# A change to a kernel

A Trainium2 kernel in Tile. Each change is traced through the code before it is run; then its result is given, and at the end why.

## The inputs

From the reference program:

~~~python
D_MODEL = 1024
BATCH = 1
SEQ = 512
DEPTH = 1
HEAD_DIM = 64
NSA_HEADS = 8
NSA_KV_GROUPS = 2
NSA_CMP_BLOCK = 32
NSA_CMP_STRIDE = 16
NSA_CMP_HIDDEN = 128
NSA_SEL_BLOCK = 64
NSA_SEL_TOPK = 16
NSA_WINDOW = 512
WIN_QBLOCK = 128
NSA_QUERY_CHUNK = 32
MOBA_HEADS = 8
MOBA_BLOCK = 256
MOBA_TOPK = 3
MOBA_QUERY_CHUNK = 16
D_FF = 2816
PLE_DIM = 256
RMS_EPS = 1e-6
NEG_INF = -1e30
TINY = 1e-30
FORCE_SCORE = 1e9
NSA_WIDTH = NSA_HEADS * HEAD_DIM
NSA_KV_WIDTH = NSA_KV_GROUPS * HEAD_DIM
MOBA_WIDTH = MOBA_HEADS * HEAD_DIM
IN_SPLITS = (NSA_WIDTH,) + (NSA_KV_WIDTH,) * 6 + (3 * NSA_HEADS,) + (MOBA_WIDTH,) * 3 + (D_MODEL, D_MODEL)
IN_WIDTH = sum(IN_SPLITS)
kernel_name = "nsa_moba_macaron_hybrid"
_drawn_inputs = setup_inputs
def setup_inputs(seed: int = 0) -> dict:
    key = jax.random.key(seed)
    ks = iter(jax.random.split(key, 40))
    def nrm(shape, scale):
        return jax.random.normal(next(ks), shape, jnp.float32) * scale
    def gain(shape):
        return 1.0 + nrm(shape, 0.02)
    L, D, F = DEPTH, D_MODEL, D_FF
    cmp_in = NSA_CMP_BLOCK * HEAD_DIM
    return {
        "x": nrm((BATCH, SEQ, D), 1.0),
        "p": nrm((L, BATCH, SEQ, PLE_DIM), 1.0),
        "ffn1_norm": gain((L, D)),
        "ffn1_w1": nrm((L, D, F), D ** -0.5),
        "ffn1_w3": nrm((L, D, F), D ** -0.5),
        "ffn1_w2": nrm((L, F, D), F ** -0.5),
        "mix_norm": gain((L, D)),
        "w_in": nrm((L, D, IN_WIDTH), D ** -0.5),
        "cmp_pos_k": nrm((L, NSA_CMP_BLOCK, HEAD_DIM), 0.1),
        "cmp_w1_k": nrm((L, cmp_in, NSA_CMP_HIDDEN), cmp_in ** -0.5),
        "cmp_w2_k": nrm((L, NSA_CMP_HIDDEN, HEAD_DIM), NSA_CMP_HIDDEN ** -0.5),
        "cmp_pos_v": nrm((L, NSA_CMP_BLOCK, HEAD_DIM), 0.1),
        "cmp_w1_v": nrm((L, cmp_in, NSA_CMP_HIDDEN), cmp_in ** -0.5),
        "cmp_w2_v": nrm((L, NSA_CMP_HIDDEN, HEAD_DIM), NSA_CMP_HIDDEN ** -0.5),
        "w_up_nsa": nrm((L, NSA_WIDTH, D), NSA_WIDTH ** -0.5),
        "w_up_moba": nrm((L, MOBA_WIDTH, D), MOBA_WIDTH ** -0.5),
        "w_out": nrm((L, D, D), D ** -0.5),
        "ffn2_norm": gain((L, D)),
        "ffn2_w1": nrm((L, D, F), D ** -0.5),
        "ffn2_w3": nrm((L, D, F), D ** -0.5),
        "ffn2_w2": nrm((L, F, D), F ** -0.5),
        "ple_norm": gain((L, D)),
        "w_ple_gate": nrm((L, D, D), D ** -0.5),
        "w_ple": nrm((L, PLE_DIM, D), PLE_DIM ** -0.5),
        "final_norm": gain((D,)),
    }
def setup_inputs(seed=0):
    import zlib
    import numpy as np
    out = dict(_drawn_inputs(seed))
    spreads = {}
    factors = {'ffn1_norm': 6.888,
     'mix_norm': 7.796,
     'cmp_pos_k': 8.0,
     'cmp_pos_v': 28.592,
     'ffn2_norm': 8.0,
     'ple_norm': 64.0,
     'final_norm': 8.131,
     'w_ple_gate': 3.683}
    for name, (base, spread) in spreads.items():
        noise = np.random.default_rng([zlib.crc32(name.encode()), seed]).standard_normal(out[name].shape)
        drawn = base * np.exp(spread * noise) if base else spread * noise
        out[name] = jnp.asarray(drawn.astype(out[name].dtype))
    for name, factor in factors.items():
        out[name] = (out[name] * factor).astype(out[name].dtype)
    return out
~~~

## The kernel

This version passes the check below. Parts that the changes do not touch are left out, as marked.

~~~python
from contextlib import ExitStack
import concourse.bass as bass
import concourse.tile as tile
from concourse import mybir
from concourse.masks import make_identity
from concourse._compat import with_exitstack
F32 = mybir.dt.float32
F32R = mybir.dt.float32r
AF = mybir.ActivationFunctionType
ALU = mybir.AluOpType
AX = mybir.AxisListType
P = 128
S = 512
D = 1024
KD = D // P
FF = 2816
NF = FF // P
BIG = 1e30
EPS = 1e-6
NC_BLK = 31
PLAIN = {"a": 6, "b": 5}
class Weights:
    def __init__(self, nc, pools, units, ahead, split):
        self.nc, (self.raw, self.hl) = nc, pools
        self.units, self.ahead, self.nsplit = units, ahead, split
        self.loaded, self.parts, self.at = {}, {}, 0
        self.n_load = self.n_split = 0
        self.out_pool = None
        self.hi_on_pool = set()
        self.pieces = 2
        self.limit = len(units)
    def _load(self):
        u = self.n_load
        ap = self.units[u][1]
        t = self.raw.tile([P, 1024], F32, tag="raw", name=f"raw{u}")
        w = ap.shape[-1]
        if u >= self.pieces:
            self.nc.sync.dma_start(t[:, :w], ap)
        self.loaded[u] = (t, w)
        self.n_load += 1
    def load_piece(self, u, a, b):
        while self.n_load <= u:
            self._load()
        self.nc.sync.dma_start(self.loaded[u][0][:, a:b], self.units[u][1][:, a:b])
    def _split(self):
        u = self.n_split
        while self.n_load <= u:
            self._load()
        t, w = self.loaded.pop(u)
        nc = self.nc
        if len(self.units[u]) > 2:
            hl = self.out_pool.tile([P, 2, 1024], F32R, tag=f"whl{u}", name=f"whl{u}")
        else:
            hl = self.hl.tile([P, 2, 1024], F32R, tag="whl", name=f"whl{u}")
        src, hi, lo = t[:, :w], hl[:, 0, :w], hl[:, 1, :w]
        key = self.units[u][0]
        if key[0] == "wgate":
            both = hl.rearrange("p z c -> p (z c)")[:, :2 * w].rearrange("p (k z c) -> p z k c", z=2, c=24)
            src, hi, lo = src.rearrange("p (k c) -> p k c", c=24), both[:, 0], both[:, 1]
        early = key[0] == "win" and key[1] < 7
        if key[0] in self.hi_on_pool and not early:
            nc.gpsimd.tensor_scalar(hi, src, 1.0, 0.0, op0=ALU.mult, op1=ALU.add)
        else:
            nc.scalar.activation(hi, src, AF.Copy)
        nc.vector.tensor_sub(lo, src, hi.bitcast(F32))
        self.parts[u] = hl
        self.n_split += 1
    def split_piece(self, u, a, b, hl):
        t = self.loaded[u][0]
        self.nc.gpsimd.tensor_scalar(hl[:, 0, a:b], t[:, a:b], 1.0, 0.0, op0=ALU.mult, op1=ALU.add)
        self.nc.vector.tensor_sub(hl[:, 1, a:b], t[:, a:b], hl[:, 0, a:b].bitcast(F32))
    def skip(self, n):
        for u in range(n):
            self.loaded.pop(u)
        self.n_split = self.at = n
        self._split()
    def get(self, key):
        u = self.at
        assert self.units[u][0] == key, (self.units[u][0], key)
        n = len(self.units)
        while self.n_split <= min(u + self.nsplit, n - 1, self.limit):
            if len(self.units[self.n_split]) > 2 and self.out_pool is None:
                break
            self._split()
        while self.n_load <= min(u + self.ahead, n - 1):
            self._load()
        self.at += 1
        return self.parts.pop(u)
    def take(self, key):
        u = self.at
        assert self.units[u][0] == key and self.n_split == u, (self.units[u][0], key)
        while self.n_load <= min(u + 2, len(self.units) - 1):
            self._load()
        self.at = self.n_split = u + 1
        return self.loaded.pop(u)[0]
@with_exitstack
def tile_hybrid_layer(ctx: ExitStack, tc: tile.TileContext, io, out):
    nc = tc.nc
    PSUM = bass.MemoryType.PSUM
    act, dve, pool, pe = nc.scalar, nc.vector, nc.gpsimd, nc.tensor
    def sbuf(stack, name, bufs=1):
        return stack.enter_context(tc.tile_pool(name=name, bufs=bufs, reuse_waits="tile"))
    cst = sbuf(ctx, "cst")
    hp = sbuf(ctx, "hp")
    up = sbuf(ctx, "up")
    nrm = sbuf(ctx, "nrm", 2)
    wraw = sbuf(ctx, "wraw", 3)
    whl = sbuf(ctx, "whl", 3)
    ps = ctx.enter_context(tc.tile_pool(name="ps", bufs=2, space=PSUM))
    def bank(tag, name):
        return ps.tile([P, 512], F32, tag=tag, name=name, bufs={"s": 3, "po": 1}.get(tag, 2))
    units = []
    for f in range(NF):
        units += [(("w1a", f), io["w1a"][f])]
        if f < PLAIN["a"]:
            units += [(("w3a", f), io["w3a"][f])]
    W2 = [(0, 8), (8, 16), (16, 22)]
    for d in range(KD):
        units += [(("w2a", d, c), io["w2a"][d][:, a * P:b * P]) for c, (a, b) in enumerate(W2)]
    win = lambda t: (("win", t), io["win"][t])
    cw1 = lambda kv, c: (("cw1", kv, c), io["cw1"][kv][c])
    units += [win(0), win(1), (("wgate",), io["wgate"]), win(3), win(4)] + [cw1(0, 0), win(5), cw1(0, 1), win(6), cw1(1, 0), cw1(1, 1), win(7)]
    GA, GB = 23, 31
    n0, n1 = 3, 3
    W0 = [8, 9, 10] + [GA + x for x in range(n0)]
    W1 = [11, 12, 13] + [GA + n0 + x for x in range(n1)]
    W5 = [GA + x for x in range(n0 + n1, KD)]
    fill_order = W0 + W1 + list(range(14, 23)) + W5
    units += [win(t) for t in fill_order]
    for d2 in range(4):
        units += [win(GB + 2 * d2), win(GB + 2 * d2 + 1)]
        units += [(("un", d2), io["wun"][d2]), (("um", d2), io["wum"][d2])]
    units += [(("wo", d), io["wo"][d]) for d in range(KD)]
    for f in range(NF):
        units += [(("w1b", f), io["w1b"][f])]
        if f < PLAIN["b"]:
            units += [(("w3b", f), io["w3b"][f])]
    for d in range(KD):
        units += [(("w2b", d, c), io["w2b"][d][:, a * P:b * P]) for c, (a, b) in enumerate(W2)]
    units += [(("ple", k), io["wple"][k * P:(k + 1) * P, :]) for k in range(2)]
    units += [(("wpg", k), io["wpg"][k * P:(k + 1) * P, :], 1) for k in range(KD)]
    W = Weights(nc, (wraw, whl), units, 4, 2)
    h = [None] * KD
    warm = hp.tile([P, P], F32, tag="h7", name="warm")
    dve.memset(warm, 0.0)
    dummy = cst.tile([P, 1], F32, name="dummy")
    act.activation(dummy, warm[:, 0:1], AF.Copy)
    wb = bank("po", "warm")
    for _ in range(2):
        pe.matmul(wb, lhsT=warm, rhs=warm.unsqueeze(1).to_broadcast([P, 4, P]), start=True, stop=True)
    gain = cst.tile([P, 4, KD], F32, name="gain")
    act.dma_start(gain, io["gains"])
    W.hi_on_pool = {"win"}
    for k in range(KD):
        h[k] = hp.tile([P, S], F32, tag=f"h{k}", name=f"h{k}")
        nc.sync.dma_start(h[k], io["xT"][:, k, :])
        if k % 2 == 0:
            for u in range(2):
                W.load_piece(u, k * P, k * P + 256)
    ident = cst.tile([P, P], F32, name="ident")
    make_identity(nc, ident)
    ones = cst.tile([P, P], F32, name="ones")
    pool.memset(ones, 1.0)
    eps = cst.tile([P, 1], F32, name="eps")
    pool.memset(eps, EPS)
    uh, ul = [None] * KD, [None] * KD
    ssum, last_part = [None], [None]
    def scaled(d, n, squares=True):
        uh[d] = up.tile([P, S], F32R, tag=f"uh{d}", name=f"uh{n}_{d}")
        ul[d] = up.tile([P, S], F32R, tag=f"ul{d}", name=f"ul{n}_{d}")
        g = gain[:, n, d:d + 1]
        last_part[0] = act.activation(uh[d], h[d], AF.Identity, scale=g)
        dve.scalar_tensor_tensor(ul[d], h[d], g, uh[d].bitcast(F32), op0=ALU.mult, op1=ALU.subtract)
        if squares:
            add_squares(d, n)
    def add_squares(d, n):
        if d == 0:
            ssum[0] = nrm.tile([P, S], F32, tag="ssum", bufs=1, name=f"ssum{n}")
            act.activation(ssum[0], h[d], AF.Square)
        else:
            sq = nrm.tile([P, S], F32, tag="sq", name=f"sq{n}_{d}")
            act.activation(sq, h[d], AF.Square)
            dve.tensor_add(ssum[0], ssum[0], sq)
    def norm_rows(n):
        b = bank("t", f"nb{n}")
        for i in range(4):
            pe.matmul(b[:, 2 * i:2 * i + 2], lhsT=ssum[0][:, i * P:(i + 1) * P], rhs=ones[:, 0:2], start=True, stop=True)
        c = nrm.tile([P, 8], F32, tag="rc", bufs=1, name=f"rc{n}")
        act.activation(c, b[:, 0:8], AF.Sqrt, bias=eps, scale=1.0 / D)
        dve.reciprocal(c, c)
        rb = bank("t", f"rb{n}")
        for i in range(4):
            pe.transpose(rb[:, i * P:(i + 1) * P], c[:, 2 * i:2 * i + 1].to_broadcast([P, P]), ident)
        r = nrm.tile([P, S], F32, tag="R", bufs=1, name=f"R{n}")
        act.activation(r, rb, AF.Copy)
        return r
    last_mm = [None]
    def mm3(out_ap, w, ah, al, first, last):
        pe.matmul(out_ap, lhsT=w[:, 0], rhs=ah, start=first, stop=False)
        pe.matmul(out_ap, lhsT=w[:, 0], rhs=al, start=False, stop=False)
        last_mm[0] = pe.matmul(out_ap, lhsT=w[:, 1], rhs=ah, start=False, stop=last)
    def split2(hi, lo, src):
        act.activation(hi, src, AF.Copy)
        dve.tensor_sub(lo, src, hi.bitcast(F32))
    def ffn_seven(sfx, n, PLAIN, again, first=None):
        st = ExitStack()
        gp = sbuf(st, "g" + sfx)
        fp = sbuf(st, "fm" + sfx)
        sp = sbuf(st, "cw" + sfx, 2)
        tp = sbuf(st, "ft" + sfx, 2)
        w1, w3 = io["w1" + sfx], io["w3" + sfx]
        ghl = [None] * NF
        gf = [None] * NF
        H = S // 2
        Q = D // 2
        def parts(t, src):
            act.activation(t[:, 0], src, AF.Copy)
            dve.tensor_sub(t[:, 1], src, t[:, 0].bitcast(F32))
        def gate(f, b1, b3):
            t1 = tp.tile([P, S], F32, tag="t1", name=f"t1{sfx}{f}")
            dve.tensor_mul(t1, b1, R)
            act.activation(t1, t1, AF.Silu)
            if f < PLAIN - 1:
                t3 = tp.tile([P, S], F32, tag="t3", name=f"t3{sfx}{f}")
            else:
                t3 = gf[f] = home(f)
            dve.tensor_mul(t3, b3, R)
            dve.tensor_mul(t3, t3, t1)
            if f < PLAIN - 1:
                ghl[f] = gp.tile([P, 2, S], F32R, tag=f"g{f}", name=f"g{sfx}{f}")
                parts(ghl[f], t3)
        def home(f):
            j = f - (PLAIN - 1)
            if j < 2 * KD:
                return up.tile([P, S], F32, tag=("uh", "ul")[j // KD] + str(j % KD), name=f"gf{sfx}{f}")
            return hp.tile([P, S], F32, tag=f"h{j - 2 * KD}", name=f"gf{sfx}{f}")
        lo_, hi_ = slice(0, H), slice(H, S)
        f11, f13, f2, f42 = [], [], [], []
        form = {
            "b11": lambda k, z: f11[k][:, z],
            "t1": lambda k, z: f13[k][:, z, lo_],
            "t3": lambda k, z: f13[k][:, z, hi_],
            "b21": lambda k, z: f2[k][:, z, lo_],
            "b22": lambda k, z: f2[k][:, z, hi_],
            "t4": lambda k, z: f42[k][:, z, lo_],
            "t2": lambda k, z: f42[k][:, z, hi_],
        }
        def form_tiles():
            t = fp.tile([P, 4, 2, H], F32R, tag="fa", name="f11")
            f11.extend(t[:, k] for k in range(4))
            for to, c in ((f13, "b"), (f2, "c"), (f42, "d")):
                for x in range(2):
                    t = fp.tile([P, 2, 2, S], F32R, tag=f"f{c}{x}", name=f"f{c}{x}")
                    to.extend(t[:, k] for k in range(2))
        def normal(d):
            dve.scalar_tensor_tensor(h[d], h[d], gain[:, n - 1, d:d + 1], R, op0=ALU.mult, op1=ALU.mult)
        def forms(k):
            if not f11:
                form_tiles()
            a, b = h[k], h[k + 4]
            parts(f11[k], a[:, lo_])
            parts(f2[k], b)
            dve.tensor_sub(a[:, lo_], a[:, lo_], a[:, hi_])
            dve.tensor_sub(a[:, hi_], a[:, hi_], b[:, hi_])
            dve.scalar_tensor_tensor(b[:, hi_], a[:, lo_], -1.0, b[:, hi_], op0=ALU.mult, op1=ALU.subtract)
            dve.tensor_add(b[:, lo_], b[:, lo_], b[:, hi_])
            parts(f13[k], a)
            parts(f42[k], b)
        raw1, raws, sums, s2h, A, B, L, x1, u2, c1, c2, ba, bb, bd = ({} for _ in range(14))
        def load_sums(f):
            if f >= NF:
                return
            t = sums[f] = sp.tile([P, 2, Q], F32, tag="s13", name=f"s13{f}")
            nc.sync.dma_start(t[:, 0], w1[f][:, 0:Q])
            nc.sync.dma_start(t[:, 1], w3[f][:, Q:D])
            pool.dma_start(t, w3[f][:, 0:Q].unsqueeze(1).to_broadcast([P, 2, Q]), accum_op=ALU.add)
        def load_last(f):
            if f >= NF:
                return
            t = raws[f] = sp.tile([P, 2, Q], F32, tag="lr", name=f"lr{f}")
            nc.sync.dma_start(t[:, 1], w3[f][:, Q:D])
        def prep_s2(f):
            t = hp.tile([P, Q], F32, tag=f"h{6 + f % 2}", name=f"s2{f}")
            dve.tensor_add(t, sums[f][:, 1], raw1[f][:, 0:Q])
            s2h[f] = sp.tile([P, 2, Q], F32R, tag="s2h", name=f"s2h{f}")
            act.activation(s2h[f][:, 0], t, AF.Copy)
            dve.tensor_add(raws[f][:, 0], t, raw1[f][:, Q:D])
            dve.tensor_sub(s2h[f][:, 1], t, s2h[f][:, 0].bitcast(F32))
        def high(to, f, src, name):
            t = to[f] = W.hl.tile([P, 2, 1024], F32R, tag="whl", name=f"{name}{f}")
            act.activation(t[:, 0], src, AF.Copy)
        def low(t, src):
            dve.tensor_sub(t[:, 1], src, t[:, 0].bitcast(F32))
        def flat(t):
            return t.rearrange("p a c -> p (a c)")
        def prod(b, w, c0, kind, first):
            fm = form[kind]
            for k in range(4):
                c = slice(c0 + k * P, c0 + (k + 1) * P)
                for wz, z in ((0, 0), (0, 1), (1, 0)):
                    pe.matmul(b, lhsT=w[:, wz, c], rhs=fm(k, z), start=(first and k == 0 and wz + z == 0),
                              stop=(k == 3 and wz == 1), skip_group_check=not first)
        def finish_t(f):
            t = hp.tile([P, H], F32, tag="h5", name=f"t{f}")
            dve.tensor_add(t, bb[f], x1[f])
            c2[f] = tp.tile([P, S], F32, tag="t3", name=f"c2{f}")
            dve.tensor_sub(c2[f][:, hi_], bd[f], t)
        def finish_c12(f):
            dve.tensor_add(c1[f][:, hi_], bb[f], x1[f])
            act.activation(c1[f][:, hi_], c1[f][:, hi_], AF.Silu)
        def finish_c21(f):
            dve.tensor_sub(c2[f][:, lo_], bd[f], u2[f])
            gf[f] = home(f)
            dve.tensor_mul(gf[f], c2[f], c1[f])
        late = iter(range(PLAIN - 1, NF))
        def convert(m, pool_, tag):
            for x in range(m):
                f = next(late, None)
                if f is None:
                    return
                if x == 0:
                    t = pool_.tile([P, m, 2, S], F32R, tag=tag, name=f"g{sfx}{tag}")
                ghl[f] = t[:, x]
                parts(ghl[f], gf[f])
        def up_first(b1, b3):
            ws = [fp.tile([P, 2, 1024], F32R, tag=t, name=f"whl{u}") for u, t in enumerate(("fa", "fb0"))]
            odd = sp.tile([P, S], F32, tag="s2h", name="odd")
            ssum[0] = nrm.tile([P, S], F32, tag="ssum", bufs=1, name="ssum0")
            sqs = []
            with tc.manual_schedule():
                for k in range(KD):
                    if k % 2 == 0:
                        W.split_piece(0, k * P, k * P + 256, ws[0])
                    scaled(k, first, False)
                    if k % 2 == 0:
                        W.split_piece(1, k * P, k * P + 256, ws[1])
                    c = slice(k * P, (k + 1) * P)
                    for b, w in zip((b1, b3), ws):
                        mm3(b, w[:, :, c], uh[k], ul[k], k == 0, k == KD - 1)
                    if k % 2 == 0:
                        sq2 = sp.tile([P, 2, S], F32, tag=("s13", "lr")[k // 4], name=f"sq0_{k}")
                    act.activation(sq2[:, k % 2], h[k], AF.Square)
                    sqs.append(sq2[:, k % 2])
                    if k == 5:
                        pool.tensor_add(odd, sqs[1], sqs[3])
                act.activation(dummy, eps, AF.Sqrt)
                pool.tensor_add(odd, odd, sqs[5])
                pool.tensor_add(odd, odd, sqs[7])
                W.skip(2)
                for k in range(2, KD, 2):
                    dve.tensor_add(ssum[0], sqs[0] if k == 2 else ssum[0], sqs[k])
                W._split()
                dve.tensor_add(ssum[0], ssum[0], odd)
        W.limit = W.at + 2 * PLAIN - 1
        last = R = None
        todo = [lambda d=d: normal(d) for d in (0, 4, 1, 5, 2, 6, 3, 7)], *([lambda k=k: forms(k)] for k in range(4))
        todo = list(todo)
        for f in range(PLAIN):
            b1, b3 = bank("mm", f"p1{sfx}{f}"), bank("s", f"p3{sfx}{f}")
            if first is not None and f == 0:
                up_first(b1, b3)
            else:
                for b, key in ((b1, "w1"), (b3, "w3")):
                    w = W.get((key + sfx, f))
                    for k in range(KD):
                        c = slice(k * P, (k + 1) * P)
                        mm3(b, w[:, :, c], uh[k], ul[k], k == 0, k == KD - 1)
                    if R is None:
                        with tc.issue_after(last_mm[0].ins):
                            R = norm_rows(sfx)
            if last is not None:
                gate(*last)
            last = (f, b1, b3)
            if R is not None and todo:
                for x in todo.pop(0):
                    x()
            if f == PLAIN - 2:
                for x in range(2):
                    load_sums(PLAIN + x)
                    load_last(PLAIN + x)
        raw1[PLAIN] = W.take(("w1" + sfx, PLAIN))
        high(A, PLAIN, raw1[PLAIN], "wa")
        low(A[PLAIN], raw1[PLAIN])
        prep_s2(PLAIN)
        gate(*last)
        with tc.manual_schedule():
            for f in range(PLAIN, NF + 1):
                now, old, end = f < NF, f > PLAIN, f == NF - 1
                if now:
                    ba[f] = bank("mm", f"pa{sfx}{f}")[:, :H]
                    prod(ba[f], A[f], 0, "b11", True)
                if old and now:
                    finish_t(f - 1)
                    low(L[f - 1], flat(raws[f - 1]))
                    load_last(f + 1)
                if now:
                    high(B, f, flat(sums[f]), "wb")
                    low(B[f], flat(sums[f]))
                    load_sums(f + 2)
                    xu = hp.tile([P, 2, H], F32, tag=f"h{3 + f % 2}", name=f"xu{f}")
                    x1[f], u2[f] = xu[:, 0], xu[:, 1]
                    act.activation(x1[f], ba[f], AF.Copy)
                    bb[f] = bank("s", f"pb{sfx}{f}")[:, :H]
                    prod(bb[f], s2h[f], 0, "t2", True)
                    prod(ba[f], A[f], Q, "b21", False)
                    dve.tensor_add(u2[f], bb[f], x1[f])
                if old:
                    prod(bb[f - 1], L[f - 1], 0, "b22", False)
                if now:
                    c1[f] = tp.tile([P, S], F32, tag="t1", name=f"c1{f}")
                    act.activation(c1[f][:, lo_], ba[f], AF.Silu)
                    if end:
                        high(L, f, flat(raws[f]), "wl")
                        low(L[f], flat(raws[f]))
                        convert(1, sp, "s13")
                    else:
                        raw1[f + 1] = W.take(("w1" + sfx, f + 1))
                        high(A, f + 1, raw1[f + 1], "wa")
                        low(A[f + 1], raw1[f + 1])
                    bd[f] = bank("t", f"pd{sfx}{f}")[:, :H]
                    prod(bd[f], B[f], 0, "t3", True)
                    if end:
                        prod(bb[f], B[f], Q, "t1", False)
                if old:
                    finish_c12(f - 1)
                if end:
                    finish_t(f)
                elif now:
                    prep_s2(f + 1)
                if old:
                    prod(bd[f - 1], L[f - 1], Q, "t4", False)
                if now and not end:
                    prod(bb[f], B[f], Q, "t1", False)
                if old:
                    finish_c21(f - 1)
                if end:
                    W.limit = len(W.units)
                    W._split()
                    convert(1, sp, "s13")
                    convert(1, sp, "lr")
                    convert(2, fp, "fa")
                elif now:
                    high(L, f, flat(raws[f]), "wl")
            W._split()
            convert(2, fp, "fb0")
            convert(2, fp, "fb1")
            W._split()
            for x in "cd":
                convert(2, fp, f"f{x}0")
                convert(2, fp, f"f{x}1")
            for tag in ("lr", "s2h", "s2h"):
                convert(1, sp, tag)
            for d in range(KD):
                h[d] = hp.tile([P, S], F32, tag=f"h{d}", name=f"hq{d}")
                pool.dma_start(h[d], again[:, d, :])
        for d in range(KD):
            b = bank("t", f"p2{sfx}{d}")
            for c, (a, e) in enumerate(W2):
                w = W.get(("w2" + sfx, d, c))
                for f in range(a, e):
                    s = slice((f - a) * P, (f - a + 1) * P)
                    mm3(b, w[:, :, s], ghl[f][:, 0], ghl[f][:, 1], f == 0, f == NF - 1)
            dve.scalar_tensor_tensor(h[d], b, 0.5, h[d], op0=ALU.mult, op1=ALU.add)
            scaled(d, n)
        st.close()
    ffn_seven("a", 1, PLAIN["a"], io["xT"], 0)
    hs = nc.dram_tensor("h_spill", (P, KD, S), F32).ap()
    for d in range(KD):
        act.dma_start(hs[:, d, :], h[d])
    mx = ExitStack()
    op_ = sbuf(mx, "o")
    mc = sbuf(mx, "mc")
    at = ExitStack()
    Rm = [None]
    def proj(key, name, tag="mm"):
        w = W.get(("win", key))
        b = bank(tag, name)
        for k in range(KD):
            c = slice(k * P, (k + 1) * P)
            mm3(b, w[:, :, c], uh[k], ul[k], k == 0, k == KD - 1)
            yield
        return b
    kp = sbuf(at, "kv", 2)
    qp = sbuf(at, "q", 4)
    cp = sbuf(at, "cmp", 2)
    tmp = sbuf(at, "tmp", 2)
    pp = sbuf(at, "p", 3)
    ptp = sbuf(at, "pt", 3)
    sm = sbuf(at, "sm", 4)
    def q_tile(t, name):
        b = yield from proj(t, name)
        qf = tmp.tile([P, S], F32, tag="f", name=name + "f")
        dve.scalar_tensor_tensor(qf, b, -0.125, Rm[0], op0=ALU.mult, op1=ALU.mult)
        q = qp.tile([P, 2, S], F32R, tag="q", name=name)
        for a in range(2):
            r, o = slice(64 * a, 64 * a + 64), slice(64 - 64 * a, 128 - 64 * a)
            act.activation(q[r, a], qf[r], AF.Copy)
            dve.tensor_sub(q[o, a], qf[r], q[r, a].bitcast(F32))
        return q
    def k_tile(t, name):
        b = yield from proj(t, name)
        kf = tmp.tile([P, S], F32, tag="f", name=name + "f")
        dve.tensor_mul(kf, b, Rm[0])
        kk = kp.tile([P, 2, 2, S], F32R, tag="k", name=name)
        for a in range(2):
            r, o = slice(64 * a, 64 * a + 64), slice(64 - 64 * a, 128 - 64 * a)
            act.activation(kk[r, a, 0], kf[r], AF.Copy)
            dve.tensor_sub(kk[r, a, 1], kf[r], kk[r, a, 0].bitcast(F32))
            pool.dma_start(kk[o, a], kk[r, a])
        return kk
    def v_tile(t, name):
        b = yield from proj(t, name)
        vf = tmp.tile([P, S], F32, tag="f", name=name + "f")
        dve.tensor_mul(vf, b, Rm[0])
        v = kp.tile([P, 4, 2, P], F32R, tag="v", name=name)
        yield
        yield
        tb = bank("t", name + "t")
        for j in range(4):
            pe.transpose(tb[:, j * P:(j + 1) * P], vf[:, j * P:(j + 1) * P], ident)
        src = tb.rearrange("p (j a d) -> p j a d", j=4, a=2)
        act.activation(v[:, :, :, 0:64], src, AF.Copy)
        dve.tensor_sub(v[:, :, :, 64:128], src, v[:, :, :, 0:64].bitcast(F32))
        return v
    ga = [None] * KD
    def ga_tile(d):
        b = yield from proj(GA + d, f"ga{d}")
        ga[d] = hp.tile([P, S], F32, tag=f"h{d}", name=f"ga{d}")
        dve.tensor_mul(ga[d], b, Rm[0])
    def drain(gen):
        while True:
            try:
                next(gen)
            except StopIteration as e:
                return e.value
    dist = mc.tile([P, S], F32, name="dist")
    pool.iota(dist, pattern=[[-1, S]], base=384, channel_multiplier=1, allow_small_or_imprecise_dtypes=True)
    pool.affine_select(out=dist, in_=dist, pattern=[[-1, S]], compare_op=ALU.is_ge, fill=BIG, base=384, channel_multiplier=1)
    distc = mc.tile([P, 4, 32], F32, name="distc")
    pool.iota(distc, pattern=[[P, 4], [-16, 32]], base=-31, channel_multiplier=1, allow_small_or_imprecise_dtypes=True)
    pool.affine_select(out=distc, in_=distc, pattern=[[P, 4], [-16, 32]], compare_op=ALU.is_ge, fill=BIG, base=-31, channel_multiplier=1)
    rmask = mc.tile([P, 4], F32, name="rmask")
    pool.memset(rmask, 1.0)
    pool.affine_select(out=rmask, in_=rmask, pattern=[[P, 4]], compare_op=ALU.is_ge, fill=0.0, base=-31, channel_multiplier=1)
    hmask = mc.tile([P, 4], F32, name="hmask")
    pool.memset(hmask, 1.0)
    for sign, base in ((1, 0), (-1, 31)):
        pool.affine_select(out=hmask, in_=hmask, pattern=[[-32 * sign, 4]], compare_op=ALU.is_ge, fill=0.0, base=base, channel_multiplier=sign)
    pos = mc.tile([P, 2, 32], F32, name="pos")
    pool.dma_start(pos, io["pos"])
    cw2 = mc.tile([P, 2, P], F32, name="cw2")
    pool.dma_start(cw2, io["cw2"])
    slope_n = [2.0 ** (-(m + 0.5)) for m in range(8)]
    slope_m = [2.0 ** (-(m + 1.0)) for m in range(8)]
    bias = [hp.tile([P, 4, 4, 32], F32, tag=f"h{6 + g}", name=f"bc{g}") for g in range(2)]
    def cmp_bias(g):
        for hg in range(4):
            pool.tensor_scalar(bias[g][:, :, hg], distc, slope_n[4 * g + hg], 1.0, op0=ALU.mult, op1=ALU.mult)
    def slope_tile(slope, name):
        t = sm.tile([P, S], F32, tag="sd", name=name, bufs=2)
        pool.tensor_scalar(t, dist, slope, 1.0, op0=ALU.mult, op1=ALU.mult)
        return t
    def cmp_in(kv, b):
        f = hp.tile([P, S], F32, tag=f"h{4 + kv}", name=f"cf{kv}")
        dve.tensor_mul(f, b, Rm[0])
        fv = f.rearrange("p (c b t) -> p t b c", b=8, t=2)
        pv = pos[:, kv].rearrange("p (a b t) -> p a t b", a=2, b=8)
        xa = ptp.tile([P, 2, 8, 2, 32], F32, tag="pt", name=f"xa{kv}")
        dve.memset(xa[:, :, :, :, 31:32], 0.0)
        for a in range(2):
            for g in range(2):
                for t in range(2):
                    r, o = slice(64 * g, 64 * g + 64), slice(64 * t, 64 * t + 64)
                    pool.tensor_add(xa[o, a, :, g, 0:31], fv[r, t, :, a:a + 31],
                                    pv[r, a, t].unsqueeze(2).to_broadcast([64, 8, 31]))
        return xa
    def cmp_parts(kv, xa):
        x = kp.tile([P, 16, 2, 64], F32R, tag="k", name=f"x{kv}")
        xv = xa.rearrange("p a b g c -> p (a b) (g c)")
        act.activation(x[:, :, 0], xv, AF.Copy)
        dve.tensor_sub(x[:, :, 1], xv, x[:, :, 0].bitcast(F32))
        return x
    def cmp_hidden(kv, x):
        b = bank("mm", f"ch{kv}")
        for c in range(2):
            w = W.get(("cw1", kv, c))
            for j in range(8):
                pe.matmul(b[:, :256], lhsT=x[:, c * 8 + j].rearrange("p a c -> p (a c)"), rhs=w[:, :, j * P:(j + 1) * P],
                          start=(c == 0 and j == 0), stop=(c == 1 and j == 7))
            if c == 0:
                yield
        e = cp.tile([64, 2, P], F32, tag="he", name=f"he{kv}", bufs=1)
# ... lines 593 to 599 left out
        hid = cp.tile([P, 64], F32, tag="hid", name=f"hid{kv}")
        act.activation(hid, tb[:, :64], AF.Copy)
        return hid
    gts = mc.tile([P, 4, 24], F32, name="gates")
    kc = mc.tile([P, 2, 2, 32], F32R, name="kc")
    vcz = mc.tile([P, 2, 4, P], F32R, name="vcz")
    def cmp_finish(hk, hv):
# ... lines 607 to 611 left out
        hr = cp.tile([P, 2, 4, 32], F32, tag="hr", name="hr", bufs=1)
# ... lines 613 to 616 left out
        vf = tmp.tile([P, 2, 4, 64], F32, tag="f", name="vcf")
# ... lines 618 to 621 left out
    def cmp_scores(g, q):
        s = tmp.tile([P, 16, 32], F32, tag="f", name=f"cp{g}")
# ... lines 624 to 637 left out
        mn = sm.tile([P, 16], F32, tag="cmn", name=f"cmn{g}")
# ... lines 639 to 641 left out
        l = sm.tile([P, 16], F32, tag="cl", name=f"cl{g}")
# ... lines 643 to 649 left out
    def cmp_probs(g, s, t):
        b = bank("t", f"ct{g}")
        sv = s.rearrange("p (i h) c -> p i (h c)", i=4)
        for i in range(4):
            pe.transpose(b[:, i * P:(i + 1) * P], sv[:, i], ident)
        act.activation(t[:, 0], b, AF.Copy)
        dve.tensor_sub(t[:, 1], b, t[:, 0].bitcast(F32))
    JG = [(0, 0, 4), (1, 0, 3), (2, 0, 2), (3, 2, 1)]
    last_exp = [None]
    class Branch:
        def __init__(self, name, q, k, v, slope, gate, head, cmp_, first, last):
            self.name, self.q, self.k, self.v, self.slope = name, q, k, v, slope
            self.gate, self.head, self.cmp, self.first, self.last = gate, head, cmp_, first, last
            self.p = self.pair = self.kk = None
        def stats(self):
            self.p = [None] * 4
            self.mn = sm.tile([P, 4], F32, tag="mn", name=self.name + "mn")
            self.l = sm.tile([P, 4], F32, tag="l", name=self.name + "l")
        def soft(self, i, b):
            w = (i + 1) * P
            p = self.p[i] = pp.tile([P, w], F32, tag=f"p{i}", name=f"{self.name}p{i}")
            dve.tensor_tensor_reduce(out=p, in0=b, in1=self.slope[:, 384 - P * i:], scale=1.0, scalar=3e38,
                                     op0=ALU.add, op1=ALU.min, accum_out=self.mn[:, i:i + 1])
            last_exp[0] = act.activation(p, p, AF.Exp, scale=-1.0, bias=self.mn[:, i:i + 1], accum_out=self.l[:, i:i + 1])
        def scores(self, i):
            if i == 3 and self.p is None:
                self.stats()
            w = (i + 1) * P
            if self.p[i] is None:
                b = bank("s", f"{self.name}s{i}")
                q = self.q[:, i * P:(i + 1) * P]
                if i == 0 and self.pair is not None:
                    self.pair.stats()
                    for z in range(2):
# ... lines 684 to 689 left out
            if i == 0:
                dve.reciprocal(self.l, self.l)
                if self.gate is not None:
                    dve.tensor_mul(self.l, self.l, gts[:, :, self.gate])
                for ii in (3, 2, 1, 0):
                    pool.tensor_scalar(self.p[ii], self.p[ii], self.l[:, ii:ii + 1], 1.0, op0=ALU.mult, op1=ALU.mult)
        def probs(self, x):
# ... lines 697 to 702 left out
            t = ptp.tile([P, 2, S], F32R, tag="pt", name=f"{n}pt{x}")
# ... lines 704 to 710 left out
        def values(self, x):
            head = self.head
            if x == 0 and self.first:
                head["po"] = bank("po", head["name"] + "po")
            po = head["po"]
            js = [0] if x == 0 else [1] if x == 1 else [2, 3]
            for j in js:
                for z in range(2):
                    pe.matmul(po[:, j * P:], lhsT=self.v[:, j, :], rhs=self.pt[j][:, z],
                              start=(self.first and j == 0 and z == 0), stop=(self.last and self.cmp is None and j == 3 and z == 1))
            if x == 2 and self.last:
                if self.cmp is not None:
                    vc, pc = self.cmp
                    for z in range(2):
# ... lines 725 to 727 left out
                t = tmp.tile([P, S], F32, tag="f", name=head["name"] + "e")
                act.activation(t[r], po[q], AF.Copy)
                dve.tensor_add(o[r], po[r], t[r])
    o_n = [op_.tile([P, S], F32, tag=f"on{t}", name=f"on{t}") for t in range(4)]
    o_m = [op_.tile([P, S], F32, tag=f"om{t}", name=f"om{t}") for t in range(4)]
# ... lines 733 to 737 left out
    for k in range(KD):
        for z, a in enumerate((uh[k], ul[k])):
            pe.matmul(bg[0:48], lhsT=wg_[:, 48 * k:48 * k + 48], rhs=a, start=(k == 0 and z == 0), stop=(k == KD - 1 and z == 1))
    xak = cmp_in(0, bk)
    xav = cmp_in(1, bv)
    gf = tmp.tile([48, S], F32, tag="f", name="gf")
# ... lines 744 to 791 left out
    def chunks(tiles):
        return sum((9 if t[:2] == "cs" else 1) if isinstance(t, str) else 9 + (2 if t in (6, 10) or (11 <= t < 23 and (t - 11) % 3 == 2) else 0) for t in tiles)
    class Fill:
        def __init__(self, tiles, slots, front=0):
            self.gen, self.n, self.slots, self.done, self.k = filler(tiles), chunks(tiles), slots, 0, 0
            self.front = front
        def __call__(self):
            self.k += 1
            want = self.front * min(self.k, 8) // 8 + (self.n - self.front) * self.k // self.slots
            while self.done < want:
                next(self.gen, None)
                self.done += 1
        def finish(self):
            for _ in self.gen:
                pass
    hist = [None, None]
    def step(br, fill):
        old = hist.pop(0)
        hist.append(br)
        if br is not None:
            br.scores(3)
        fill()
        if old is not None:
            old.probs(0)
        if br is not None:
            br.scores(2)
        fill()
        if old is not None:
            old.probs(1)
        if br is not None:
            br.scores(1)
        if old is not None:
            old.values(0)
        fill()
        if old is not None:
            old.probs(2)
        if br is not None:
            br.scores(0)
        if old is not None:
            old.values(1)
        fill()
        if old is not None:
            old.values(2)
    def nsa_group(g, q, kk, v, pc, fill, at_end=None):
        for hg in range(4):
            m = 4 * g + hg
            sl = slope_tile(slope_n[m], f"sn{m}")
            head = {"name": f"n{m}", "half": m % 2, "o": o_n[m // 2]}
            brs = [Branch(f"n{m}{br}", q[hg // 2][:, hg % 2], kk[:, br], v[:, :, br], sl, 3 * m + 1 + br, head,
                          (vcz[:, g, hg], pc) if br == 1 else None, br == 0, br == 1) for br in range(2)]
            brs[0].pair, brs[0].kk = brs[1], kk
            for br in brs:
                step(br, fill)
    pcs = [cp.tile([P, 2, S], F32R, tag="pc", name=f"pc{g}") for g in range(2)]
# ... lines 846 to 860 left out
    def gb_tile(d):
        b = yield from proj(GB + d, f"gb{d}")
        t = (dnp[0] if d else op_).tile([P, S], F32, tag="gb", name=f"gb{d}")
        dve.tensor_mul(t, b, Rm[0])
        gbq.append(t)
    g0 = gb_tile(0)
    def f2():
        for _ in range(2):
            next(g0, None)
# ... lines 870 to 877 left out
    for t in range(8):
        oh.append(dp.tile([P, S], F32R, tag=f"oh{t}", name=f"oh{t}"))
        ol.append(dp.tile([P, S], F32R, tag=f"ol{t}", name=f"ol{t}"))
# ... lines 881 to 886 left out
    def up_tile(w, e, o0, name):
        b = bank("s" if o0 else "t", name)
        for k in range(4):
            c = slice((e * 4 + k) * P, (e * 4 + k + 1) * P)
            mm3(b, w[:, :, c], oh[o0 + k], ol[o0 + k], k == 0, k == 3)
        return b
    for d2 in range(4):
# ... lines 894 to 903 left out
        for e in range(2):
# ... lines 905 to 909 left out
            mh.append(dp.tile([P, S], F32R, tag=f"mh{d}", name=f"mh{d}"))
            ml.append(dp.tile([P, S], F32R, tag=f"ml{d}", name=f"ml{d}"))
            split2(mh[d], ml[d], t)
            h[d] = hp.tile([P, S], F32, tag=f"h{d}", name=f"hr{d}")
            act.dma_start(h[d], hs[:, d, :])
    hs2 = nc.dram_tensor("h_spill2", (P, KD, S), F32).ap()
# ... lines 916 to 927 left out
    pThl = pTp.tile([P, 2, 2, S], F32R, name="pThl")
    ptr = ExitStack()
    pT = sbuf(ptr, "pT").tile([P, 2, S], F32, name="pT")
# ... lines 931 to 933 left out
    ptr.close()
    ffn_seven("b", 3, PLAIN["b"], hs2)
    rp = sbuf(ctx, "wres")
    lp = sbuf(ctx, "pl", 2)
    hn_p = sbuf(ctx, "hn")
    fg = hn_p.tile([P, D], F32, name="fg")
# ... lines 940 to 942 left out
    hn = [hn_p.tile([P, D], F32, tag=f"hn{i}", name=f"hn{i}") for i in range(4)]
    pl = [hn_p.tile([P, D], F32, tag=f"pl{i}", name=f"plv{i}") for i in range(4)]
# ... lines 945 to 959 left out
    rn = hn_p.tile([P, 8], F32, name="rn")
# ... lines 961 to 969 left out
    fin = hn_p.tile([P, 4, 8], F32, name="fin")
    for i in range(4):
# ... lines 972 to 974 left out
        for e, (c0, c1) in enumerate(parts):
# ... lines 976 to 982 left out
            gt = lp.tile([P, 512], F32, tag="gt", name=f"gt{i}{e}")[:, :n]
            last_sig = act.activation(gt, b, AF.Sigmoid, scale=rn[:, 2 * i:2 * i + 1])
            if i == 3 and e == 2:
                with tc.issue_after(last_sig.ins):
                    act.activation(fin[:, 0, 5:6], eps, AF.Sqrt)
# ... lines 988 to 990 left out
            dve.tensor_mul(hn[i][:, c], hn[i][:, c], fg[:, c])
            if e < len(parts) - 1:
                dve.scalar_tensor_tensor(ss, fin[:, i, e:e + 1], 1.0 / D, ss if e else eps, op0=ALU.mult, op1=ALU.add)
        act.activation(r, fin[:, i, e:e + 1], AF.Sqrt, bias=ss, scale=1.0 / D)
# ... lines 995 to 999 left out
def _layout(inputs):
# ... lines 1001 to 1003 left out
    L = {}
    def cols(w):
        k, n = w.shape[0] // P, w.shape[1] // P
        return c(w.reshape(k, P, n, P).transpose(2, 1, 0, 3).reshape(n, P, k * P))
# ... lines 1008 to 1034 left out
def kernel(**inputs):
# ... lines 1036 to 1039 left out
    L = _layout(inputs)
    nc = _bacc.Bacc("TRN2", target_bir_lowering=False, num_devices=1)
    arrays, io = {}, {}
    for name, a in L.items():
        arrays[f"in_{name}"] = a
        io[name] = nc.dram_tensor(f"in_{name}", a.shape, _mybir.dt.from_np(a.dtype), kind="ExternalInput").ap()
    out = nc.dram_tensor("out_0", (S, D), F32, kind="ExternalOutput").ap()
# ... lines 1047 to 1051 left out
~~~

## The check

Each version is built for the chip and then run in the instruction-level simulator with its race detector on. The run must end, and the outputs must be finite and agree with the reference within bounds. A version can fail by a data race, a semaphore race, a deadlock, NaN or inf, wrong values, a read of memory that it has not written, or a refusal by the build. The simulator fills memory that was never written with NaN and refuses most reads of bytes that still belong to an earlier tile. Tile gives a tile its slot at its first write; tiles of one tag take their slots in the order in which the code first writes them, while other ready work may be reordered; a deadlock over slots is found when the kernel is built.

## Change 1, to the kernel above

~~~diff
--- before.py
+++ after.py
@@ -18,7 +18,7 @@
 BIG = 1e30
 EPS = 1e-6
 NC_BLK = 31
-PLAIN = {"a": 6, "b": 5}
+PLAIN = {"a": 5, "b": 4}
 class Weights:
     def __init__(self, nc, pools, units, ahead, split):
         self.nc, (self.raw, self.hl) = nc, pools
~~~

### Trace

1. The diff has one hunk.
   - `PLAIN = {"a": 6, "b": 5}` becomes `{"a": 5, "b": 4}`.
   - It reaches `units` (number of `w3a`/`w3b` entries), the local `PLAIN` of `ffn_seven`, `W.limit`, tags `g{f}`, `home`, `late`, the `todo` pops, and the first trip of the seven-product loop.

2. Weight list. Does `take` still meet its assertion `self.n_split == u`?
   - For "a", units 0..9 are w1a/w3a pairs for f = 0..4, and unit 10 is `("w1a", 5)`. `W.limit = W.at + 2 * PLAIN - 1` = 9.
   - `W.skip(2)` sets `n_split` to 2, and its split plus the later `W._split()` bring it to 4. The `get` calls for units 2..9 split up to min(u+2, 9), so `n_split` ends at 10 when `W.take(("w1a", 5))` runs. The keys and the count agree.
   - For "b" the same arithmetic holds with 8 entries ahead of `("w1b", 4)`.

3. `home`. Does an extra tile land on a tag in use?
   - For "a", j = f - 4 runs 0..17: 16 tiles on uh/ul, then f=20 on h0 and f=21 on h1.
   - For "b", j = f - 3 runs 0..18, ending on h0, h1, h2.
   - The loop's scratch uses h3/h4 (`xu`), h5 (`t`) and h6/h7 (`s2`), so h0..h2 are free of it. The reload `h[d] = hp.tile(...)` is written after the converts that read these tiles. No overlap is found.

4. `convert` capacity. `late` yields 22 - 4 = 18 tiles in "a" and 19 in "b". The calls provide s13 1+1, lr 1, fa 2, fb0 2, fb1 2, c0/c1/d0/d1 8, then lr, s2h, s2h 3: 20 places. All are converted. The g-tags shrink to g0..g3 and g0..g2, so space falls there.

5. `todo`. It holds `[lambda d=d: normal(d) for d in ...]` and four lists with `forms(k)`: five entries. One entry is popped per trip by `if R is not None and todo: for x in todo.pop(0): x()`. Are there five popping trips?
   - "a", f=0: `first` is 0, so `up_first(b1, b3)` runs. The `R = norm_rows(sfx)` line is in the else branch, so R stays None and nothing pops.
   - f=1: R is made after the w1 product; the eight `normal` calls pop.
   - f=2: `forms(0)`, which also calls `form_tiles()`. f=3: `forms(1)`. f=4: `forms(2)`.
   - `range(5)` ends there. `forms(3)` remains in `todo`, and no later line pops `todo`.
   - Formerly f=5 supplied that trip.
   - "b": R is made at f=0, so four trips f=0..3 pop `normal` and forms 0, 1, 2. `forms(3)` is left over again.

6. What reads the results of `forms(3)`?
   - `form_tiles` makes `f11` by `f11.extend(t[:, k] for k in range(4))`, so `f11[3]` exists as an access pattern; only `parts(f11[3], a[:, lo_])` would write it. The same holds for `f13[3]`, `f2[3]`, `f42[3]`, the second halves of fb1, fc1 and fd1.
   - First seven-product trip, f=5: `prod(ba[f], A[f], 0, "b11", True)` runs `for k in range(4)`. At k=3 it issues `pe.matmul(b, lhsT=w[:, wz, c], rhs=fm(k, z), ...)` with rhs `f11[3][:, z]`. Nothing wrote it under that name.

7. What lies in those bytes? Tag fa in pool `fm` has one buffer. In "a" `up_first` put `whl0`, [P, 2, 1024], there: 8192 bytes per partition. The new f11 tile is [P, 4, 2, 256], also 8192 bytes, so it covers the same slot. It gets the slot at `forms(0)`'s write; only k = 0..2 are rewritten, 6144 bytes. The last 2048 bytes still belong to the earlier tile. The later `b21`, `t2`, `t3` reads reach the other unwritten halves, of which fb1 had no earlier tile in the printed lines.

8. Slot waits. The f11 tile still has a first write at `forms(0)`, and fb1, fc1, fd1 get theirs from `forms(2)`. Their readers follow in program order, so no missing producer semaphore is implied and no cycle over slots is seen.

9. Weighing. The left-over `forms(3)` is certain on every schedule: the PE matmul at f=5, k=3 reads `f11[3]`, bytes that still hold the earlier fa tile, before any NaN or wrong sum can reach an output. The left-out lines in `_layout`, `kernel` and others do not touch `todo`. The forecast is a refused read of unwritten or stale tile memory.

Verdict before the run: it reads memory that it has not written, or goes out of bounds (chance of passing: 2 in 100).

### Result

The version read memory that it had not written, or went out of bounds.

~~~text
RuntimeError: Attempt to read data for sbuf tensor f11_432 (id: 68) accessed memory that's potentially conflicting with
  - whl0_134 (line 326, id: 22)
~~~

## Trying a fix

Step 5 found the fault and step 7 its bytes: `f11` (id 68) lies over `whl0` (id 22), and `forms(3)` never runs. The repair must fit all four forms into three pops after `normal`, in both calls. Grouping them in `todo` keeps them ahead of `prep_s2`.

~~~diff
--- before.py
+++ after.py
@@ -354,5 +354,5 @@
         W.limit = W.at + 2 * PLAIN - 1
         last = R = None
-        todo = [lambda d=d: normal(d) for d in (0, 4, 1, 5, 2, 6, 3, 7)], *([lambda k=k: forms(k)] for k in range(4))
+        todo = [lambda d=d: normal(d) for d in (0, 4, 1, 5, 2, 6, 3, 7)], *([lambda k=k: forms(k) for k in ks] for ks in ((0,), (1,), (2, 3)))
         todo = list(todo)
         for f in range(PLAIN):
~~~

Four entries now meet four popping trips in both calls, so `forms(2)` and `forms(3)` fill the last quarters before the first `b11` product and before h7 or h6 is reused by `prep_s2`. No tile is added. The 18 and 19 converts fit 20 places. What remains is the rounding of one more seven-product tile per call and anything in left-out lines that depends on `PLAIN`; both look small. Chance of passing: 88 in 100.

The patched version passed the check.

The run confirms that the empty quarter of `f11` was the fault and that calls "a" and "b" both finish within bounds; it was not run on a chip. The patch cures the fault: the missing writes now happen. "The repair must fit all four forms into three pops" is too strong: a drain of `todo` after the loop, before `prep_s2`, would also write them (not run). Given up is one form per trip: `forms(2)` and `forms(3)` share the last one.

## Why change 1 failed

With one entry popped per trip and no pop after the loop, the number of trips that can pop must be at least the number of entries in `todo`, and the guard `if R is not None and todo:` makes that number depend on where R is made. With `PLAIN` at 6 and 5, call "a" popped at f=1 to f=5 and call "b" at f=0 to f=4, five pops each. Nothing else protected these lines.

A chip would be harmed too (not run): by the code, the `b11` matmul at k=3 would use old weight parts of `whl0` in place of the form of `h[3]`.

The trace in hindsight. Step 5 decided it: it ran the trips by hand and found `forms(3)` left in `todo`. Steps 6 and 7 named the first reader, the tile it reads and the earlier tile; the message confirms the two tiles.

Recounted: 18 and 19 late tiles against 20 places, `n_split` = 10 at the `take`, 8192 and 6144 bytes; all agree.

The patched version settles the doubts of steps 2, 3, 4 and 8, since it keeps the new `PLAIN`. The left-over in call "b" is gone there as well: four entries meet the four pops at f=0 to f=3. No deciding step rested on left-out lines.

To carry over. When a change shortens a loop that also empties a work list one entry per trip, count the trips that really pop, leaving out those where the guard is still false, against the length of the list.
